# A change to a kernel

A Trainium2 kernel in Tile. Each change is traced through the code before it is run; then its result is given, and at the end why.

## The inputs

From the reference program:

~~~python
D_MODEL = 1024
BATCH = 1
SEQ = 512
DEPTH = 1
SB_HEADS = 8
SB_HEAD_DIM = 64
SB_WIDTH = SB_HEADS * SB_HEAD_DIM
Q_BLOCK = 128
CONV_WIDTH = D_MODEL // 2
CONV_K = 3
MEM_LEN = 256
MEM_HEADS = 4
MEM_HEAD_DIM = D_MODEL // MEM_HEADS
FFN_HIDDEN = -(-8 * D_MODEL // (3 * 256)) * 256
EPS = 1e-6
IN_SPLITS = (SB_WIDTH, SB_WIDTH, SB_WIDTH, CONV_WIDTH, CONV_WIDTH, CONV_WIDTH, D_MODEL, D_MODEL)
IN_WIDTH = sum(IN_SPLITS)
GRID_W = 64
CTX_LEN = 256
N_MIXERS = 2
N_MOD = 6
NORM_EPS = 1e-6
NA_HEADS = 16
NA_HEAD_DIM = D_MODEL // NA_HEADS
NA_WIN_H = 8
NA_WIN_W = 16
HY_FILTER_WIDTH = 64
HY_EMB_DIM = 33
HY_BANDS = (HY_EMB_DIM - 1) // 2
HY_SHORT_WIDTH = 3
HY_DECAY_TARGET = 1e-2
HY_SHORT_DECAY_PCT = 0.3
HY_LONG_DECAY_PCT = 1.5
D_FF = 2816
FFN_CONV_WIDTH = 3
_drawn_inputs = setup_inputs
def setup_inputs(seed=0):
    out = dict(first_inputs(seed))
    for name, value in second_inputs(seed + 1).items():
        if name != "x":
            out[name + "_2"] = value
    return out
def setup_inputs(seed=0):
    import zlib
    import numpy as np
    out = dict(_drawn_inputs(seed))
    spreads = {}
    factors = {'norm_mem_q': 8.0,
     'norm_mem_kv': 7.546,
     'l0_norm1_2': 8.0,
     'l0_na_q_gain_2': 8.0,
     'l0_na_k_gain_2': 8.0,
     'l0_na_rpb_2': 8.0,
     'l0_ffn_conv_b_2': 29.532,
     'l0_norm2_2': 7.713}
    for name, (base, spread) in spreads.items():
        noise = np.random.default_rng([zlib.crc32(name.encode()), seed]).standard_normal(out[name].shape)
        drawn = base * np.exp(spread * noise) if base else spread * noise
        out[name] = __import__('jax').numpy.asarray(drawn.astype(out[name].dtype))
    for name, factor in factors.items():
        out[name] = (out[name] * factor).astype(out[name].dtype)
    return out
~~~

## The kernel

This version passes the check below. Parts that the changes do not touch are left out, as marked.

~~~python
import contextlib
import numpy as np
import concourse.bacc as bacc
import concourse.bass as bass
import concourse.tile as tile
from concourse import mybir
from concourse.bass_utils import run_bass_kernel_spmd
F32 = mybir.dt.float32
F32R = mybir.dt.float32r
AF = mybir.ActivationFunctionType
ALU = mybir.AluOpType
AX = mybir.AxisListType
PSUM = bass.MemoryType.PSUM
D = 1024
KT = 8
T = 512
HID = 2816
NH = HID // 128
EPS = 1e-6
NEG = -1e30
VECS = [
    ("norm_mix", 8), ("norm_mem_q", 8), ("norm_mem_kv", 8), ("norm_ffn", 8), ("norm_final", 8),
    ("conv0", 4), ("conv1", 4), ("conv2", 4),
    ("norm1", 8), ("norm2", 8), ("c", 8), ("c_ctx", 8), ("b_mod", 48),
    ("qg", 1), ("kg", 1),
    ("cw0", 22), ("cw1", 22), ("cw2", 22), ("cb", 22),
]
VOFF = {}
_n = 0
for _name, _w in VECS:
    VOFF[_name] = (_n, _w)
    _n += _w
NVEC = _n
BANKS = {"lin": 3, "att": 4, "o": 1}
TAGS = {"x": 8, "mv": 16, "qk": 14, "v": 16, "A": 8, "P": 8, "pt": 6, "t": 9}
PACE = 2.29
PACE0 = 1.0
AHEAD = 3
LATE = 4
LAG = 2
STEP = 2
SB0 = 2.0
SB = 0.52
ADA_J = 2.6
ADA_M = 3.4
FILL = [("p", 1), ("p", 2), ("v", 1), ("p", 3), ("p", 4), ("v", 2), ("p", 5), ("p", 6), ("v", 3), ("p", 7)]
HIDDEN = ["qk"] * 7 + ["v"] * 4
def shape_constants():
    p = np.arange(128)
    ident = np.eye(128, dtype=np.float32)
    mean = np.full((128, 128), 1.0 / D, np.float32)
    block = np.where(p[:, None] // 64 == p[None, :] // 64, 1.0 / 64, 0.0).astype(np.float32)
    tri = np.where(p[:, None] >= p[None, :], -1.0, 0.0).astype(np.float32)
    neg = np.full((128, 128), -1.0, np.float32)
    emean = np.full((128, 128), EPS / D, np.float32)
    return np.concatenate([ident, mean, block, emean, tri, neg], axis=1)
def bias_index():
    pos = (np.arange(64) - 8) % 64
    queries = [np.arange(0, 16), np.arange(16, 32), np.arange(48, 64)]
    keys = [pos[0:32], pos[16:48], np.r_[pos[0:16], pos[48:64]]]
    blocks = []
    for qc, kc in zip(queries, keys):
        qc, kc = np.repeat(qc, 8)[:, None], np.repeat(kc, 8)[None, :]
        r = np.arange(8)
        qr, kr = np.tile(r, 16)[:, None], np.tile(r, 32)[None, :]
        start = np.clip(qc - 8, 0, 48)
        inside = (kc >= start) & (kc < start + 16)
        blocks.append(np.where(inside, (kr - qr + 7) * 31 + (kc - qc + 15), 15 * 31))
    return np.concatenate(blocks, axis=1)
def stationary(w):
    k, m = w.shape
    return w.reshape(k // 128, 128, m // 128, 128).transpose(2, 0, 1, 3)
def chunks(tiles):
    t = tiles.reshape(-1, 8, 128, 128)
    return np.ascontiguousarray(t.transpose(0, 2, 1, 3).reshape(-1, 128, 1024))
def moving(w, width, kper):
    k, m = w.shape
    t = w.reshape(k // (128 * kper), kper, 128, m // width, width).transpose(3, 0, 2, 1, 4)
    return np.ascontiguousarray(t.reshape(-1, 128, kper * width))
def feature_major(a):
    return np.ascontiguousarray(a.T.reshape(KT, 128, -1))
def layout(inp):
    g = {n: np.asarray(a) for n, a in inp.items()}
    out = {"x": feature_major(g["x"][0]), "mem": feature_major(g["mem"][0]), "ctx": feature_major(g["ctx_2"][0])}
    w_in = g["w_in"][0]
    s_in = stationary(w_in)
    out["w_qk"] = chunks(np.stack([s_in[0:4], s_in[4:8]], axis=1))
    out["w_v"] = moving(w_in[:, 1024:1536], 512, 2)
    out["w_conv"] = chunks(np.stack([s_in[12:16], s_in[20:24], s_in[16:20]], axis=1))
    out["w_gb"] = chunks(s_in[32:40])
    out["w_gate"] = chunks(np.concatenate(
        [stationary(g["w_branch_b"][0]), s_in[24:32], stationary(g["w_branch_a"][0])], axis=1))
    out["w_mix"] = chunks(stationary(g["w_mix_out"][0]))
    out["w_mem_q"] = chunks(stationary(g["w_mem_q"][0]))
    out["w_mem_k"] = chunks(stationary(g["w_mem_kv"][0][:, :1024]))
    out["w_mem_v"] = moving(g["w_mem_kv"][0][:, 1024:], 512, 2)
    out["w_mem_o"] = chunks(stationary(g["w_mem_o"][0]))
    def ffn_in(w):
        s = stationary(w)
        return chunks(np.stack([s[:NH], s[NH:]], axis=1))
    def ffn_out(w):
        s = stationary(w)
        return chunks(np.stack([s[:, :11], s[:, 11:]], axis=0))
    out["w_f1i"] = ffn_in(g["w_ffn_in"][0])
    out["w_f1o"] = ffn_out(g["w_ffn_out"][0])
    out["w_mod"] = np.ascontiguousarray(g["l0_w_mod_2"].reshape(8, 128, 6, 1024).transpose(2, 0, 1, 3))
    qkv = g["l0_na_w_qkv_2"]
    s_qkv = stationary(qkv)
    out["w_nqk"] = chunks(np.stack([s_qkv[8:16], s_qkv[0:8]], axis=1))
    out["w_nv"] = moving(qkv[:, 2048:], 256, 4)
    s_o = stationary(g["l0_na_w_o_2"])
    out["w_no"] = chunks(np.concatenate([s_o[:, :6].reshape(48, 128, 128), s_o[:, 6:].reshape(16, 128, 128)]))
    out["w_f2i"] = ffn_in(g["l0_ffn_w_up_2"])
    out["w_f2o"] = ffn_out(g["l0_ffn_w_down_2"])
    rpb = g["l0_na_rpb_2"].reshape(16, 15 * 31)
    rpb = np.concatenate([rpb, np.full((16, 1), NEG, np.float32)], axis=1)
    out["bias"] = np.ascontiguousarray(rpb[:, bias_index()])
    cw, cw2 = g["conv_w"][0], g["l0_ffn_conv_w_2"]
    vec = {
        "norm_mix": g["norm_mix"], "norm_mem_q": g["norm_mem_q"], "norm_mem_kv": g["norm_mem_kv"],
        "norm_ffn": g["norm_ffn"], "norm_final": g["norm_final"],
        "conv0": cw[0], "conv1": cw[1], "conv2": cw[2],
        "norm1": g["l0_norm1_2"], "norm2": g["l0_norm2_2"], "c": g["c_2"], "c_ctx": g["c_ctx_2"],
        "b_mod": g["l0_b_mod_2"],
        "qg": np.concatenate([g["l0_na_q_gain_2"]] * 2), "kg": np.concatenate([g["l0_na_k_gain_2"]] * 2),
        "cw0": cw2[0], "cw1": cw2[1], "cw2": cw2[2], "cb": g["l0_ffn_conv_b_2"],
    }
    out["vec"] = np.ascontiguousarray(
        np.concatenate([vec[n].reshape(w, 128).T for n, w in VECS], axis=1))
    out["const"] = shape_constants()
    return out
class Body:
    def __init__(self, tc, i, o, pools):
        self.tc, self.nc, self.i, self.o = tc, tc.nc, i, o
        self.cp, self.mp, self.wp, self.sp, self.pp, self.dp = pools
        self.turn = 0
        self.lin_tags = ["lin", "att"]
    def t(self, tag, dt=F32, cols=512):
        return self.mp.tile([128, cols], dt, tag=tag, bufs=TAGS[tag], padded_shape=[128, 512], name=tag)
    def small(self, cols):
        return self.sp.tile([128, cols], F32, tag="sm", bufs=24, padded_shape=[128, 8], name="sm")
    def bank(self, tag):
        return self.pp.tile([128, 512], F32, tag=tag, bufs=BANKS[tag], name=tag)
    def lin(self):
        self.turn += 1
        return self.bank(self.lin_tags[self.turn % len(self.lin_tags)])
    def att(self):
        return self.bank("att")
    def vec(self, name, j=0):
        a, w = VOFF[name]
        return self.V[:, a + j:a + j + 1]
    def mm(self, out, lhs, rhs, start, stop):
        return self.nc.tensor.matmul(out, lhs, rhs, start=start, stop=stop, skip_group_check=True)
    def chunk(self, src):
        nc = self.nc
        raw = self.wp.tile([128, 1024], F32, tag="raw", bufs=2, name="raw")
        nc.sync.dma_start(raw, src)
        wh = self.wp.tile([128, 1024], F32R, tag="wh", bufs=3, name="wh")
        nc.scalar.copy(wh, raw)
        wl = self.wp.tile([128, 1024], F32R, tag="wl", bufs=3, name="wl")
        nc.vector.tensor_sub(wl, raw, wh.bitcast(F32))
        return wh, wl
    def spread(self, src, tag):
        nc = self.nc
        raw = self.wp.tile([128, 1024], F32, tag="raw", bufs=2, name="raw")
        nc.sync.dma_start(raw, src)
        res = []
        for e in range(2):
            hi, lo = self.split(raw[:, e * 512:e * 512 + 512], tag)
            res += [(hi[:, s:s + 128], lo[:, s:s + 128]) for s in range(0, 512, 128)]
        return res
    def stream(self, name, ahead=False):
        src = self.i[name]
        state = {"c": -1, "w": None, "n": 0}
        if ahead:
            state["c"], state["w"] = 0, self.chunk(src[0])
        def nxt():
            c, off = divmod(state["n"], 8)
            if c != state["c"]:
                state["c"], state["w"] = c, self.chunk(src[c])
            state["n"] += 1
            s = slice(off * 128, off * 128 + 128)
            return state["w"][0][:, s], state["w"][1][:, s]
        return nxt
    def three(self, out, w, m, start, stop):
        (wh, wl), (mh, ml) = w, m
        self.mm(out, wh, mh, start, False)
        self.mm(out, wh, ml, False, False)
        self.mm(out, wl, mh, False, stop)
    def linear(self, nxt, mv, n=512):
        P = self.lin()
        for k in range(len(mv)):
            self.three(P[:, :n], nxt(), mv[k], k == 0, k == len(mv) - 1)
        return P
    def split(self, src, tag, n=512):
        nc = self.nc
        hi = self.t(tag, F32R, n)
        nc.scalar.copy(hi, src)
        lo = self.t(tag, F32R, n)
        nc.vector.tensor_sub(lo, src, hi.bitcast(F32))
        return hi, lo
    def split_scaled(self, src, col, tag, n=512):
        nc = self.nc
        hi = self.t(tag, F32R, n)
        nc.scalar.activation(hi, src, AF.Copy, scale=col)
        lo = self.t(tag, F32R, n)
        nc.vector.scalar_tensor_tensor(out=lo, in0=src, scalar=col, in1=hi.bitcast(F32),
                                       op0=ALU.mult, op1=ALU.subtract)
        return hi, lo
    def m2rstd(self, v, out, tmp, eps=EPS):
        nc = self.nc
        nc.scalar.activation(out, v, AF.Ln, bias=self.eps if eps == EPS else self.eps2)
        nc.scalar.activation(out, out, AF.Exp, scale=-0.5)
        last = nc.scalar.activation(tmp, out, AF.Square)
        nc.vector.scalar_tensor_tensor(out=tmp, in0=v, scalar=eps, in1=tmp, op0=ALU.add, op1=ALU.mult)
        nc.vector.scalar_tensor_tensor(out=out, in0=tmp, scalar=-3.0, in1=out, op0=ALU.add, op1=ALU.mult)
        return last
    def sumsq(self, tiles, n=512, cols=None):
# ... lines 219 to 231 left out
    def mean(self, acc, n=512):
        V = self.att()
        self.mm(V[:, :n], self.c_mean, acc, True, True)
        return V[:, :n]
    def rstd(self, v, n=512, tag="t", eps=EPS, last=False):
        nc = self.nc
        r = self.t(tag, F32, n)
        tmp = self.t("t", F32, n)
        norm = self.m2rstd(v, r, tmp, eps)
        nc.vector.tensor_scalar(r, r, -0.5, None, op0=ALU.mult)
        return (r, norm) if last else r
    def after(self, later, earlier):
        self.tc.add_manual_dep(later.ins, earlier.ins.name,
                               mybir.DependencyInfo(mybir.DependencyClass.NoSync, mybir.DependencyReason.DATA),
                               reason="table order")
    def tables(self):
        self.tc.keep_in_program_order(self.nc.scalar.preload_act_table_set("natural_log_exp_and_others"))
    def setup(self):
        nc, i = self.nc, self.i
        eps = self.cp.tile([128, 1], F32, name="eps")
        nc.vector.memset(eps, EPS)
        self.eps = eps
        start = self.cp.tile([128, 1], F32, name="start")
        nc.scalar.copy(start, eps)
        self.tables()
        self.V = self.cp.tile([128, NVEC], F32, name="V")
        nc.sync.dma_start(self.V, i["vec"])
        self.X = []
        for k in range(KT):
# ... lines 261 to 263 left out
            if k == 0:
                self.w_qk = self.stream("w_qk", True)
        eps2 = self.cp.tile([128, 1], F32, name="eps2")
        nc.vector.memset(eps2, EPS * EPS)
        self.eps2 = eps2
        ones = self.cp.tile([128, 1], F32, name="ones")
        nc.vector.memset(ones, 1.0)
        self.ones = ones
        g = self.cp.tile([128, 2], F32, name="g")
# ... lines 273 to 275 left out
        self.mods = self.cp.tile([128, 64], F32, name="mods")
    def constants(self):
        nc, i = self.nc, self.i
        C = self.cp.tile([128, 512], F32, name="C")
        nc.sync.dma_start(C, i["const"][:, 0:512])
        S = self.t("t", F32, 256)
        nc.sync.dma_start(S, i["const"][:, 512:768])
        self.ident, self.c_mean, self.c_block, self.c_emean = (C[:, j:j + 128] for j in range(0, 512, 128))
        R = self.cp.tile([128, 256], F32R, name="R")
        nc.scalar.copy(R, S)
        self.tri, self.neg = R[:, 0:128], R[:, 128:256]
    def adaln(self):
        nc = self.nc
        late = None
        for v in range(6):
            srcs = [(0, 0)] + ([(1, 48)] if v < 2 else [])
            for half in range(2):
                accs = [self.t("pt") for _ in srcs]
                for k in range(KT):
                    if k == LATE and late:
                        self.adaln_columns(*late)
                    w = self.t("t")
# ... lines 298 to 308 left out
    def adaln_columns(self, v, half, srcs, accs):
        nc = self.nc
        b = VOFF["b_mod"][0] + v * 8 + half * 4
        for (src, off), acc in zip(srcs, accs):
            P = self.att()
            for j in range(4):
                nc.tensor.transpose(P[:, j * 128:j * 128 + 128], acc[:, j * 128:j * 128 + 128], self.ident)
            o = off + v * 8 + half * 4
            m = self.mods[:, o:o + 4]
            nc.vector.tensor_reduce(m, P.rearrange("p (j k) -> p j k", j=4), axis=AX.X, op=ALU.add)
            nc.vector.tensor_add(m, m, self.V[:, b:b + 4])
    def mod(self, v, k, ctx=False):
        o = (48 if ctx else 0) + v * 8 + k
        return self.mods[:, o:o + 1]
# ... lines 323 to 350 left out
    def causal(self, a):
        self.nc.gpsimd.affine_select(out=a, in_=a, pattern=[[1, 128]], compare_op=ALU.is_gt, fill=0.0, base=0,
                                     channel_multiplier=-1)
    def sb_values(self, h, st, oacc):
        nc = self.nc
        z, sp = st["z"], st["sp"]
        O = self.bank("o")
        parts = []
        def apply(kb):
            v = self.SV[kb][h // 4][:, (h % 4) * 128:(h % 4) * 128 + 128]
            for n, a in enumerate(parts[kb]):
                self.mm(O[:, kb * 128:512], v, a, kb == 0 and n == 0, n == 1)
        for kb in (3, 2, 1, 0):
            for kk in range(kb, 4):
# ... lines 365 to 385 left out
    def fold(self, O, oacc, odd):
        nc = self.nc
        tmp = self.t("t")
        nc.scalar.copy(tmp[0:64], O[64:128])
        nc.vector.tensor_add(oacc[odd * 64:odd * 64 + 64], O[0:64], tmp[0:64])
    def stacks(self, hi, lo, n, tag, both):
        nc = self.nc
        res = []
        for e in range(2):
            s = slice(e * 64, e * 64 + 64)
            if both:
                a, b = self.t(tag, F32R, n), self.t(tag, F32R, n)
                for half in range(2):
                    d = slice(half * 64, half * 64 + 64)
                    nc.sync.dma_start(a[d].bitcast(F32), hi[s].bitcast(F32))
                    nc.sync.dma_start(b[d].bitcast(F32), lo[s].bitcast(F32))
                res.append((a, b))
            else:
                a = self.t(tag, F32R, n)
                nc.sync.dma_start(a[0:64].bitcast(F32), hi[s].bitcast(F32))
                nc.sync.dma_start(a[64:128].bitcast(F32), lo[s].bitcast(F32))
                res.append(a)
        return res
    def mix(self):
        nc, i = self.nc, self.i
        mv = [self.split_scaled(self.X[k], self.vec("norm_mix", k), "mv") for k in range(KT)]
        w_qk = self.w_qk
        self.lin_tags = ["lin"]
        def q_unit(dst, P=None):
            if P is None:
                P = self.linear(w_qk, mv)
            q = self.t("t")
            nc.vector.scalar_tensor_tensor(out=q, in0=P, scalar=0.125, in1=r, op0=ALU.mult, op1=ALU.mult)
            dst["q"] = self.stacks(*self.split(q, "t"), 512, "qk", True)
        def k_unit(dst, P=None):
            if P is None:
                P = self.linear(w_qk, mv)
            k = self.t("t")
            nc.vector.tensor_mul(k, P, r)
            dst["k"] = self.stacks(*self.split(k, "t"), 512, "qk", False)
        pairs = [{} for _ in range(4)]
        Pq = self.linear(w_qk, mv)
        Pk = self.linear(w_qk, mv)
        self.constants()
        wv = [self.chunk(i["w_v"][0])]
        r = self.rstd(self.mean(self.sumsq(self.X)))
        q_unit(pairs[0], Pq)
        k_unit(pairs[0], Pk)
        Pc = self.att()
        for tt in range(4):
            nc.tensor.transpose(Pc[:, tt * 128:tt * 128 + 128], r[:, tt * 128:tt * 128 + 128], self.ident)
        rc = self.small(4)
        nc.vector.tensor_copy(rc, Pc[:, 0:512:128])
        Ps = [self.bank(t) for t in ("lin", "att", "att", "att")]
        for c in range(4):
            wh, wl = wv.pop() if wv else self.chunk(i["w_v"][c])
            for kk in range(2):
                k = c * 2 + kk
                s = slice(kk * 512, kk * 512 + 512)
                for tt in range(4):
                    ts = slice(tt * 128, tt * 128 + 128)
                    self.three(Ps[tt], (mv[k][0][:, ts], mv[k][1][:, ts]), (wh[:, s], wl[:, s]), k == 0, k == 7)
        self.SV = []
        for tt in range(4):
            both = []
            for g in range(2):
                V = self.t("v", F32R)
# ... lines 453 to 463 left out
        def conv_units(j):
            P = self.linear(w_conv, mv)
# ... lines 466 to 468 left out
            P = self.linear(w_conv, mv)
# ... lines 470 to 477 left out
            P = self.linear(w_conv, mv)
# ... lines 479 to 482 left out
        def fill_units():
            for pair in range(4):
                if pair < 3:
                    q_unit(pairs[pair + 1])
                    yield
                    k_unit(pairs[pair + 1])
                    yield
                yield from conv_units(pair)
                if pair < 3:
                    yield
            for j in range(KT):
                P = self.linear(w_gb, mv)
# ... lines 495 to 501 left out
        def scores(h):
            p = pairs[h // 2]
            state[h] = {}
            return self.sb_scores(p["k"][h % 2], *p["q"][h % 2], state[h])
        for _ in scores(0):
            pass
        due = [0]
        def pace(n):
            due[0] += n
            while due[0] > 0 and next(fill, 0) is None:
                due[0] -= 1
        pace(SB0)
        for h in range(8):
            if h % 2 == 0:
                o = self.t("t")
            a = scores(h + 1) if h < 7 else iter(())
            for _ in self.sb_values(h, state.pop(h), o):
                next(a, None)
                pace(SB)
            for _ in a:
                pass
            if h % 2:
                oa.append(self.split(o, "v"))
        for _ in fill:
            pass
        self.lin_tags = ["lin", "att"]
        self.memory_norm()
        for j, m in enumerate(mb):
# ... lines 530 to 534 left out
        for j in range(KT):
            m = mb[j]
            P = self.linear(w_gate, yb)
            nc.vector.tensor_mul(m, P, m)
            P = self.linear(w_gate, mv)
# ... lines 540 to 542 left out
            P = self.linear(w_gate, oa)
# ... lines 544 to 552 left out
        for j in range(KT):
            P = self.linear(w_mix, merged)
            nc.vector.tensor_add(self.X[j], self.X[j], P)
    def memory_norm(self):
        nc, i = self.nc, self.i
        M = []
# ... lines 559 to 575 left out
    def memory(self):
# ... lines 577 to 580 left out
        K = []
        for j in range(KT):
            P = self.linear(w_k, mm, 256)[:, :256]
# ... lines 584 to 589 left out
        MV = [[None] * 2 for _ in range(2)]
        for half in range(2):
            Ps = [self.lin() for _ in range(2)]
            for c in range(4):
                wh, wl = self.chunk(i["w_mem_v"][half * 4 + c])
                for kk in range(2):
                    k = c * 2 + kk
                    s = slice(kk * 512, kk * 512 + 512)
                    for tt in range(2):
                        ts = slice(tt * 128, tt * 128 + 128)
                        self.three(Ps[tt], (mm[k][0][:, ts], mm[k][1][:, ts]), (wh[:, s], wl[:, s]), k == 0, k == 7)
            for tt in range(2):
                MV[tt][half] = self.split(Ps[tt], "v")
# ... lines 603 to 607 left out
        def query(h):
            q = []
            for d in range(2):
                P = self.linear(w_q, xq)
                t = self.t("t")
                nc.vector.scalar_tensor_tensor(out=t, in0=P, scalar=0.0625, in1=r, op0=ALU.mult, op1=ALU.mult)
                q.append(self.split(t, "qk"))
            qs_[h] = q
        def scores(h):
            q = qs_.pop(h)
            S = [self.att(), self.att()]
            for qb in range(4):
                dst = S[qb // 2][:, qb % 2 * 256:qb % 2 * 256 + 256]
                qs = slice(qb * 128, qb * 128 + 128)
                for d in range(2):
                    self.three(dst, (q[d][0][:, qs], q[d][1][:, qs]), K[h * 2 + d], d == 0, d == 1)
            Pr = []
            for b in range(2):
# ... lines 626 to 640 left out
        def values(h):
            Pr = Pr_.pop(h)
            PT = []
            for kt in range(2):
                P = self.att()
# ... lines 646 to 650 left out
            for d in range(2):
                P = self.att()
                for kt in range(2):
                    c0 = h % 2 * 256 + d * 128
                    vh, vl = MV[kt][h // 2]
                    self.three(P, (vh[:, c0:c0 + 128], vl[:, c0:c0 + 128]), PT[kt], kt == 0, kt == 1)
                os_.append(self.split(P, "A" if h < 2 else "qk"))
        self.lin_tags = ["lin"]
        query(0)
        query(1)
# ... lines 661 to 666 left out
        values(3)
        self.lin_tags = ["lin", "att"]
        w_o = self.stream("w_mem_o")
        for j in range(KT):
            P = self.linear(w_o, os_)
            nc.vector.tensor_add(self.X[j], self.X[j], P)
    def ffn1(self):
        self.tables()
        nc = self.nc
        xf = [self.split_scaled(self.X[k], self.vec("norm_ffn", k), "mv") for k in range(KT)]
        r, norm = self.rstd(self.mean(self.sumsq(self.X)), last=True)
        self.silu_c = self.cp.tile([128, 16], F32, name="silu_c")
        a, _ = VOFF["c"]
        self.after(nc.scalar.activation(self.silu_c, self.V[:, a:a + 16], AF.Silu), norm)
        w_i, w_o = self.stream("w_f1i"), self.stream("w_f1o")
        ada = self.adaln()
        due = [0.0]
        def pace(us):
            due[0] += us
            while due[0] > 0:
                due[0] -= next(ada, due[0])
        for half in range(2):
            hid = []
            for j in range(11):
                tag = HIDDEN[j]
                P = self.linear(w_i, xf)
                g = self.t("t")
                nc.vector.tensor_mul(g, P, r)
                nc.scalar.activation(g, g, AF.Silu)
                P = self.linear(w_i, xf)
                nc.vector.tensor_mul(g, g, r)
                nc.vector.tensor_mul(g, P, g)
                hid.append(self.split(g, tag))
                pace(ADA_J)
            if half:
                for _ in ada:
                    pass
                self.tables()
                acc, acc2 = self.t("pt"), self.t("pt")
            for m in range(KT):
                P = self.linear(w_o, hid)
                x = self.X[m]
                nc.vector.tensor_add(x, x, P)
                pace(ADA_M)
                if half:
                    for a, s in ((acc2, self.vec("norm_final", m)), (acc, 1.0)):
                        if m == 0:
                            nc.scalar.activation(a, x, AF.Square, scale=s)
                        else:
                            q = self.t("t")
                            nc.scalar.activation(q, x, AF.Square, scale=s)
                            nc.vector.tensor_add(a, a, q)
            if not half:
                self.context()
        self.acc, self.acc2 = acc, acc2
    def context(self):
        self.tables()
        nc, i = self.nc, self.i
        scale1 = self.cp.tile([128, 16], F32, name="scale1")
        a = VOFF["norm1"][0]
        nc.vector.scalar_tensor_tensor(out=scale1[:, 8:16], in0=self.mods[:, 56:64], scalar=1.0,
                                       in1=self.V[:, a:a + 8], op0=ALU.add, op1=ALU.mult)
        nc.vector.scalar_tensor_tensor(out=scale1[:, 0:8], in0=self.mods[:, 8:16], scalar=1.0,
                                       in1=self.V[:, a:a + 8], op0=ALU.add, op1=ALU.mult)
        b = VOFF["norm_final"][0]
        nc.vector.scalar_tensor_tensor(out=scale1[:, 0:8], in0=scale1[:, 0:8], scalar=-0.5,
                                       in1=self.V[:, b:b + 8], op0=ALU.mult, op1=ALU.mult)
        Cx = []
        for k in range(0, KT, 2):
            t = self.t("P")
            for e in range(2):
                nc.sync.dma_start(t[:, e * 256:e * 256 + 256], i["ctx"][k + e])
                Cx.append(t[:, e * 256:e * 256 + 256])
        rm = self.rstd(self.mean(self.sumsq(Cx, 256), 256), 256)
        hc = []
        for k in range(KT):
            nc.vector.scalar_tensor_tensor(out=Cx[k], in0=Cx[k], scalar=scale1[:, 8 + k:9 + k], in1=rm,
                                           op0=ALU.mult, op1=ALU.mult)
            if k % 2 == 0:
                hi2, lo2 = self.t("A", F32R), self.t("A", F32R)
            s = slice(k % 2 * 256, k % 2 * 256 + 256)
            nc.scalar.activation(hi2[:, s], Cx[k], AF.Identity, bias=self.mod(0, k, True))
            nc.vector.scalar_tensor_tensor(out=lo2[:, s], in0=Cx[k], scalar=self.mod(0, k, True),
                                           in1=hi2[:, s].bitcast(F32), op0=ALU.add, op1=ALU.subtract)
            hc.append((hi2[:, s], lo2[:, s]))
        self.hc, self.scale1 = hc, scale1
    def neighbourhood(self):
        self.tables()
        nc, i = self.nc, self.i
        hc, scale1 = self.hc, self.scale1
        def group_weights(g):
            return self.chunk(i["w_nv"][g * 2]), self.chunk(i["w_nv"][g * 2 + 1])
        w_qk = self.stream("w_nqk")
        pairs = [{} for _ in range(8)]
        groups = [{} for _ in range(4)]
        groups[0]["w"] = group_weights(0)
        pairs[0]["w"] = [w_qk() for _ in range(KT)]
        V = self.att()
        self.mm(V, self.c_mean, self.acc2, True, False)
        self.mm(V, self.c_emean, self.acc, False, True)
        r1 = self.t("t")
        self.m2rstd(V, r1, self.t("t"), EPS * EPS)
        hn = []
        scaled = {}
        for k in range(1, KT, 2):
            scaled[k] = self.t("P")
            nc.scalar.activation(scaled[k], self.X[k], AF.Copy, scale=scale1[:, k:k + 1])
        for k in range(KT):
            t = self.t("t")
            for c0, c1 in ((0, 56), (56, 64)):
                j0 = (c0 + 8) % 64
                tv = t[:, j0 * 8:(j0 + c1 - c0) * 8].rearrange("p (c r) -> p c r", r=8)
                xv, rv = (a.rearrange("p (r c) -> p c r", r=8)[:, c0:c1] for a in (scaled.get(k, self.X[k]), r1))
                if k in scaled:
                    nc.gpsimd.tensor_mul(tv, xv, rv)
                else:
                    nc.vector.scalar_tensor_tensor(out=tv, in0=xv, scalar=scale1[:, k:k + 1], in1=rv,
                                                   op0=ALU.mult, op1=ALU.mult)
            hi, lo = self.t("mv", F32R), self.t("mv", F32R)
            nc.scalar.activation(hi, t, AF.Identity, bias=self.mod(0, k))
            nc.vector.scalar_tensor_tensor(out=lo, in0=t, scalar=self.mod(0, k), in1=hi.bitcast(F32),
                                           op0=ALU.add, op1=ALU.subtract)
            hn.append((hi, lo))
        def headnorm(P, n, gcol, turn=0):
            a, b = self.t("t", F32, n), self.t("t", F32, n)
            nc.scalar.activation(a, P[:, :n], AF.Square)
            V = self.att()[:, :n]
            self.mm(V, self.c_block, a, True, True)
            self.m2rstd(V, b, a)
            for d0, d1, s0 in ((0, n - turn, turn), (n - turn, n, 0))[:2 if turn else 1]:
                nc.vector.scalar_tensor_tensor(out=a[:, d0:d1], in0=P[:, s0:s0 + d1 - d0], scalar=gcol,
                                               in1=b[:, s0:s0 + d1 - d0], op0=ALU.mult, op1=ALU.mult)
            return self.split(a, "t", n)
        def weights():
            return [w_qk() for _ in range(KT)]
        def kc_unit(p):
            P = self.lin()
            for k in range(KT):
                self.three(P[:, :256], p["w"][k], hc[k], k == 0, k == KT - 1)
                if k % STEP == STEP - 1 and k < KT - 1:
                    yield 0.36 * STEP
            hi, lo = headnorm(P, 256, self.kg)
            c2 = self.t("qk", F32R)
            p["c"] = [c2[:, 0:256], c2[:, 256:512]]
            for e in range(2):
                s = slice(e * 64, e * 64 + 64)
                nc.sync.dma_start(p["c"][e][0:64].bitcast(F32), hi[s].bitcast(F32))
                nc.sync.dma_start(p["c"][e][64:128].bitcast(F32), lo[s].bitcast(F32))
            yield 0.36 * STEP
        def k_unit(p):
            P = self.lin()
            for k in range(KT):
                self.three(P, p["w"][k], hn[k], k == 0, k == KT - 1)
                if k % STEP == STEP - 1 and k < KT - 1:
                    yield 0.72 * STEP
            p["k"] = self.stacks(*headnorm(P, 512, self.kg), 512, "qk", False)
            yield 0.72 * STEP
        def q_unit(p):
            P = self.lin()
            for k in range(KT):
                self.three(P, w_qk(), hn[k], k == 0, k == KT - 1)
                if k % STEP == STEP - 1 and k < KT - 1:
                    yield 0.72 * STEP
            p["q"] = self.stacks(*headnorm(P, 512, self.qg, 64), 512, "qk", True)
            yield 0.72 * STEP
        def v_unit(g, n):
            d = groups[g]
            if n == 0:
                if "w" not in d:
                    d["w"] = group_weights(g)
                d["v"] = []
            src, tt = (hc, n) if n < 2 else (hn, n - 2)
            P = self.lin()[:, 0:256]
            ts = slice(tt * 128, tt * 128 + 128)
            for k in range(KT):
                w = d["w"][k // 4]
                s = slice(k % 4 * 256, k % 4 * 256 + 256)
                self.three(P, (src[k][0][:, ts], src[k][1][:, ts]), (w[0][:, s], w[1][:, s]), k == 0, k == 7)
                if k % STEP == STEP - 1 and k < KT - 1:
                    yield 0.33 * STEP
            V = self.t("v", F32R)
            v4 = V.rearrange("p (h two d) -> p h two d", h=4, two=2)
            sv = P.rearrange("p (h d) -> p h d", h=4)
            nc.scalar.copy(v4[:, :, 0, :], sv)
            nc.vector.tensor_sub(v4[:, :, 1, :], sv, v4[:, :, 0, :].bitcast(F32))
            d["v"].append(V)
            yield 0.33 * STEP
        def outer(a):
            return a.rearrange("p (a s) -> p a s", s=128)[:, 0:4:3, :]
        def soft(h, st):
            p = pairs[h // 2]
            (Q1, Q2), K, KC = p["q"][h % 2], p["k"][h % 2], p["c"][h % 2]
            b01 = self.t("v")
            nc.sync.dma_start(b01, i["bias"][h, :, 0:512])
            b3 = self.t("v", F32, 256)
            nc.sync.dma_start(b3, i["bias"][h, :, 512:768])
            bias = [b01[:, 0:256], b01[:, 256:512], b01[:, 256:512], b3]
            m, nm, mc, ss = (self.small(4) for _ in range(4))
            st["P"] = []
            for b in range(4):
                A = self.att()
                keys = K[:, b * 128:b * 128 + 256] if b < 3 else outer(K)
                for dst, kv in ((A[:, 256:512], KC), (A[:, 0:256], keys)):
                    self.mm(dst, Q1[:, b * 128:b * 128 + 128], kv, True, False)
                    self.mm(dst, Q2[:, b * 128:b * 128 + 128], kv, False, True)
                mb, mcb, nmb, sb = (x[:, b:b + 1] for x in (m, mc, nm, ss))
                nc.vector.tensor_reduce(mcb, A[:, 256:512], axis=AX.X, op=ALU.max)
                nc.vector.tensor_tensor_reduce(out=A[:, 0:256], in0=A[:, 0:256], in1=bias[b], op0=ALU.add,
                                               op1=ALU.max, scale=1.0, scalar=mcb, accum_out=mb)
                nc.vector.tensor_scalar(nmb, mb, -1.0, None, op0=ALU.mult)
                P = self.t("P")
                nc.scalar.activation(P, A, AF.Exp, bias=nmb, accum_out=sb)
                nc.vector.reciprocal(sb, sb)
                nc.vector.tensor_scalar(P, P, sb, None, op0=ALU.mult)
                st["P"].append(P)
                yield
        def apply(h, st, oacc):
            P0, P1, P2, P3 = st["P"]
            V = groups[h // 4]["v"]
            def c(p, j):
                return p[:, j * 128:j * 128 + 128]
            O = self.bank("o")
            plan = [
                ([c(p, 2) for p in st["P"]], [(V[0], O, 0)]),
                ([c(p, 3) for p in st["P"]], [(V[1], O, 0)]),
                ([c(P0, 0), c(P3, 0), c(P0, 1), c(P1, 0)], [(V[2], outer(O), 0), (V[3], O[:, 0:256], 256)]),
                ([c(P1, 1), c(P2, 0), c(P2, 1), c(P3, 1)], [(V[4], O[:, 128:384], 0), (V[5], O[:, 256:512], 256)]),
            ]
            first, late = True, None
            for part in plan + [None]:
                if part:
                    P = self.att()
                    for j, a in enumerate(part[0]):
                        nc.tensor.transpose(P[:, j * 128:j * 128 + 128], a, self.ident)
                    done = (self.split(P, "pt"), part[1])
                if late:
                    pt, uses = late
                    n = 512 // len(uses)
                    for v, dst, p0 in uses:
                        v = v[:, (h % 4) * 128:(h % 4) * 128 + 128]
                        for a in pt:
                            self.mm(dst, v, a[:, p0:p0 + n], first, False)
                            first = False
                late = done
                if part:
                    yield
            self.fold(O, oacc, h % 2)
            yield
        for unit in (v_unit(0, 0), v_unit(0, 1), kc_unit(pairs[0]), v_unit(0, 2), v_unit(0, 3), v_unit(0, 4),
                     v_unit(0, 5), k_unit(pairs[0]), q_unit(pairs[0])):
            for _ in unit:
                pass
        self.lin_tags = ["lin"]
        rf = self.rstd(self.mean(self.acc))
        spill = self.dp.tile([KT, 128, 512], F32, name="spill")
        for k in range(KT):
            nc.scalar.activation(self.X[k], self.X[k], AF.Copy, scale=self.vec("norm_final", k))
            nc.gpsimd.tensor_mul(self.X[k], self.X[k], rf)
            nc.sync.dma_start(spill[k], self.X[k])
        def pair_units(pair):
            p = pairs[pair]
            p["w"] = weights()
            yield from kc_unit(p)
            yield from k_unit(p)
            yield from q_unit(p)
        def group_units(g):
            for n in range(6):
                yield from v_unit(g, n)
        w_o = self.stream("w_no")
        os_, heads = [], []
        self.X = []
        def out_units():
            while len(os_) < 6:
                if len(heads) > len(os_):
                    os_.append(self.split(heads[len(os_)], "mv"))
                else:
                    yield 0.7
            for j in range(KT):
                x = self.t("x")
                nc.sync.dma_start(x, spill[j])
                self.X.append(x)
                P = self.lin()
                for k in range(6):
                    self.three(P, w_o(), os_[k], k == 0, k == 5)
                    yield 0.65
                self.residual(P, j, slice(0, 64))
        def fill_units():
            for kind, n in FILL:
                yield from (pair_units if kind == "p" else group_units)(n)
            yield from out_units()
        fill = fill_units()
        state = {}
        due = [0.0]
        def pace(us):
            due[0] += us
            while due[0] > 0:
                cost = next(fill, None)
                if cost is None:
                    break
                due[0] -= cost
        def start(h):
            state[h] = {}
            return soft(h, state[h])
        for _ in start(0):
            pace(PACE0)
        for h in range(16):
            if h % 2 == 0:
                o = self.t("x")
            a = start(h + 1) if h < 15 else iter(())
            for _ in apply(h, state.pop(h), o):
                next(a, None)
                pace(PACE)
            for _ in a:
                pass
            if h % 2:
                heads.append(o)
        for _ in fill:
            pass
        os_ = [self.split(o, "mv") for o in heads[6:]]
        self.lin_tags = ["lin", "att"]
        w = self.spread(i["w_no"][6], "qk") + self.spread(i["w_no"][7], "qk")
        self.w_last, self.o_last = w, os_
    def residual(self, P, j, cols):
        xv = self.X[j].rearrange("p (r c) -> p c r", r=8)[:, cols]
        self.nc.vector.scalar_tensor_tensor(out=xv, in0=P.rearrange("p (c r) -> p c r", r=8), scalar=self.mod(2, j),
                                            in1=xv, op0=ALU.mult, op1=ALU.add)
    def half(self, a, h):
        return a.rearrange("p (r c) -> p r c", r=8)[:, :, h * 32:h * 32 + 32]
    def rows(self, a):
        return a.rearrange("p (r c) -> p r c", r=8)
    def ffn2(self):
        nc = self.nc
        scale2 = self.cp.tile([128, 8], F32, name="scale2")
        a = VOFF["norm2"][0]
        nc.vector.scalar_tensor_tensor(out=scale2, in0=self.mods[:, 32:40], scalar=1.0, in1=self.V[:, a:a + 8],
                                       op0=ALU.add, op1=ALU.mult)
        nc.vector.tensor_scalar(scale2, scale2, -0.5, None, op0=ALU.mult)
        hf = [(self.t("mv", F32R), self.t("mv", F32R)) for _ in range(KT)]
        w_i, w_o = self.stream("w_f2i"), self.stream("w_f2o")
        first = [([w_i() for _ in range(KT)], self.lin()) for _ in range(AHEAD)]
        def begin(n, h):
            w, P = first[n]
            for k in range(KT):
                self.three(self.half(P, h), w[k], [self.half(a, h) for a in hf[k]], k == 0, k == KT - 1)
        def project(h):
            s = slice(h * 256, h * 256 + 256)
            acc = [self.t("pt", F32, 256) for _ in range(2)]
            for n, j in enumerate(range(KT) if h == 0 else (4, 5, 6, 7, 0, 1, 2, 3)):
                P = self.lin()[:, 0:256]
                for k in range(2):
                    self.three(P, self.w_last[j * 2 + k], [o[:, s] for o in self.o_last[k]], k == 0, k == 1)
                self.residual(P, j, slice(h * 32, h * 32 + 32))
                q = acc[n] if n < 2 else self.t("t", F32, 256)
                nc.scalar.activation(self.rows(q), self.half(self.X[j], h), AF.Square)
                if n > 1:
                    (nc.gpsimd if n % 2 else nc.vector).tensor_add(acc[n % 2], acc[n % 2], q)
                yield
            V = self.att()[:, 0:256]
            for n in range(2):
                self.mm(V, self.c_mean, acc[n], n == 0, n == 1)
            norms.append(self.t("t", F32, 256))
            self.m2rstd(V, norms[h], self.t("t", F32, 256))
        def normalise(h):
            r = norms[h]
            for k in range(KT):
                t = self.t("t", F32, 256)
                tv = self.rows(t)
                if k % 2:
                    nc.scalar.activation(tv, self.half(self.X[k], h), AF.Copy, scale=scale2[:, k:k + 1])
                    nc.gpsimd.tensor_mul(t, t, r)
                else:
                    nc.vector.scalar_tensor_tensor(out=tv, in0=self.half(self.X[k], h), scalar=scale2[:, k:k + 1],
                                                   in1=self.rows(r), op0=ALU.mult, op1=ALU.mult)
                hi, lo = (self.half(a, h) for a in hf[k])
                nc.scalar.activation(hi, tv, AF.Identity, bias=self.mod(3, k))
                nc.vector.scalar_tensor_tensor(out=lo, in0=tv, scalar=self.mod(3, k), in1=hi.bitcast(F32),
                                               op0=ALU.add, op1=ALU.subtract)
                yield
        norms = []
        for _ in project(0):
            pass
        a = normalise(0)
        for _ in project(1):
            next(a)
        for _ in a:
            pass
        for n in range(AHEAD):
            begin(n, 0)
        for _ in normalise(1):
            pass
        for n in range(AHEAD):
            begin(n, 1)
        first = [P for _, P in first]
        for half in range(2):
            hid = []
            for jj in range(11):
                j = half * 11 + jj
                A, P = (first.pop(0) if first else self.linear(w_i, hf) for _ in range(2))
                g = self.t("t")
                nc.scalar.activation(g, P, AF.Identity, scale=self.vec("cw1", j), bias=self.vec("cb", j))
                nc.vector.scalar_tensor_tensor(out=g[:, 1:], in0=P[:, :511], scalar=self.vec("cw0", j),
                                               in1=g[:, 1:], op0=ALU.mult, op1=ALU.add)
                nc.vector.scalar_tensor_tensor(out=g[:, :511], in0=P[:, 1:], scalar=self.vec("cw2", j),
# ... lines 1070 to 1073 left out
            for m in range(KT):
                P = self.linear(w_o, hid)
# ... lines 1076 to 1079 left out
def body(tc, nc, i, o, stages=("mix", "memory", "ffn1", "neighbourhood", "ffn2")):
    with contextlib.ExitStack() as st:
        pools = [st.enter_context(tc.tile_pool(name=n, bufs=1)) for n in ("cp", "mp", "wp", "sp")]
        pools.append(st.enter_context(tc.tile_pool(name="pp", bufs=1, space=PSUM)))
        pools.append(st.enter_context(tc.tile_pool(name="dp", bufs=1, space=bass.MemoryType.DRAM)))
        b = Body(tc, i, o, pools)
        b.setup()
        for s in stages:
            getattr(b, s)()
        if stages[-1] != "ffn2":
            for k in range(KT):
                nc.sync.dma_start(o["y"][k], b.X[k])
def kernel(**inputs):
    arrays = layout(inputs)
    nc = bacc.Bacc("TRN2", target_bir_lowering=False, num_devices=1)
    i = {n: nc.dram_tensor(n, a.shape, mybir.dt.from_np(a.dtype), kind="ExternalInput").ap()
         for n, a in arrays.items()}
    o = {"y": nc.dram_tensor("y", (KT, 128, T), F32, kind="ExternalOutput").ap()}
    with tile.TileContext(nc) as tc:
        body(tc, nc, i, o)
    r = run_bass_kernel_spmd(nc, [arrays], core_ids=[0])
    y = np.asarray(r.results[0]["y"])
    return np.ascontiguousarray(y.reshape(D, T).T).reshape(1, T, D)
~~~

## The check

Each version is built for the chip and then run in the instruction-level simulator with its race detector on. The run must end, and the outputs must be finite and agree with the reference within bounds. A version can fail by a data race, a semaphore race, a deadlock, NaN or inf, wrong values, a read of memory that it has not written, or a refusal by the build. The simulator fills memory that was never written with NaN and refuses most reads of bytes that still belong to an earlier tile. Tile gives a tile its slot at its first write; tiles of one tag take their slots in the order in which the code first writes them, while other ready work may be reordered; a deadlock over slots is found when the kernel is built.

## Change 1, to the kernel above

~~~diff
--- before.py
+++ after.py
@@ -33,12 +33,12 @@
 NVEC = _n
 BANKS = {"lin": 3, "att": 4, "o": 1}
 TAGS = {"x": 8, "mv": 16, "qk": 14, "v": 16, "A": 8, "P": 8, "pt": 6, "t": 9}
-PACE = 2.29
+PACE = 2.35
 PACE0 = 1.0
 AHEAD = 3
 LATE = 4
 LAG = 2
-STEP = 2
+STEP = 4
 SB0 = 2.0
 SB = 0.52
 ADA_J = 2.6
~~~

### Trace

1. The diff, in order:
 - `PACE` 2.29 → 2.35: the budget that `pace(PACE)` adds at each `apply` yield in `neighbourhood`.
 - `STEP` 2 → 4: yield granularity in `kc_unit`, `k_unit`, `q_unit`, `v_unit`.
 - No shape, operand or bank changes. What moves is code order, hence the first-write order of tags `v`, `t`, `x` and bank `att`.

2. `STEP` costs. `k % STEP == STEP - 1 and k < KT - 1` yielded at k=1,3,5 and now yields at k=3 only, each unit also ending with one yield. `kc_unit` was 4×0.72 and is 2×1.44 = 2.88. `k_unit` and `q_unit` stay 5.76, `v_unit` stays 2.64. A pair costs 14.4 and a group 15.84, as before. From `FILL`, starts are p1 0, p2 14.4, v1 28.8, p3 44.64, p4 59.04, v2 73.44, p5 89.28, p6 103.68, v3 118.08, p7 133.92, `out_units` 148.32.

3. Budget. `start(0)` yields four times at `PACE0` = 4.0. `apply` yields five times a head: four parts, then one after `fold`. After n paces D = 4 + 2.35n. A fill step runs once D exceeds the cost yielded so far.

4. Could a producer now come too late (a missing `p["c"]` or `V[5]`)? D is larger at every n, and the coarser yield points are a subset of the old ones, so fill is never behind its former position. This closes.

5. Is `qk` (14 slots, 7 tiles a pair) overrun? Pair q's `c2` is emitted when D > start + 1.44, and it is enough that pair q-2's readers come before it; they end with `soft(2(q-2)+1)` at n = 10(q-2)+4. For p2 it is n=6 against 4; p4, 25 against 24; p6, 44 against 44, where `next(a, None)` precedes `pace(PACE)`; p7, 56 against 54. Every reader is already in the code.

6. Is `v` (16 slots) overrun? Group 1's tiles come at n=12 to 17 while group 0 lives to n=20: 12 tiles plus at most 4 bias tiles. Group 2 comes at n=31 to 36, after group 0 is gone; group 3 at n=50 to 55, after group 1 is gone at n=40. It fits.

7. The `x` tag has 8 slots. The old X tiles leave after `nc.sync.dma_start(spill[k], self.X[k])`. Each pair of heads takes one `o = self.t("x")`, first written in `fold`. `out_units` takes eight more through `nc.sync.dma_start(x, spill[j])`; these stay in `self.X` through `ffn2`.

8. When does `out_units` start? D > 148.32 gives n=62, in head 12. Head 11 ended at n=60, so `heads` holds six, all six are split at once into `mv`, and no 0.7 stall is spent. Their six `x` slots become free.

9. Tile x_j is emitted when D > 148.32 + 3.9j, from six yields of 0.65. x0 comes at n=62, x1 at n=64 (D=154.4 > 152.22). The seventh head tile, o6, is first written in head 12's fold, before pace 65. The last head tile, o7, is first written in head 14's fold. Head 14 owns n=71 to 75, and the fold lies between paces 74 and 75.

10. Which side of that fold does x7 fall on? Its threshold is 148.32 + 27.3 = 175.62. D(73) = 175.55, not enough; D(74) = 177.9, so x7's DMA is emitted at pace 74, before the fold. At 2.29, D(74) = 173.46 and D(75) = 175.75, so x7 followed o7's fold.

11. First writes of the tag now run x0, x1, o6, x2 … x6, x7, o7. Through x6 with o6, eight slots are full. x7 can still get one: o6's split after the loop is independent work, has `mv` room (12 + 4 = 16), and may move ahead to release o6. Then x0 to x7 hold all eight, and o7 has none.

12. Can any x_j be released before o7? `project` in `ffn2` reads `self.X[j]` in `residual` after a matmul on `self.o_last`, and `o_last` includes the split of o7. So o7 waits for an X release, X's readers wait on o7's split. The cycle is closed. In the old order o7 came ninth, took o6's slot, was split and freed it for x7.

13. Part of `ffn2` is left out, but those lines lie after `project`, so they cannot release X earlier. The arithmetic fixes the order on every schedule, so the forecast is a slot deadlock found at build.

Verdict before the run: it deadlocks (chance of passing: 4 in 100).

### Result

The version deadlocked.

~~~text
DeadlockException: Deadlock detected!
Tile x_11281 (needed by I-11451, InstTensorTensor from kernel.py::390) is waiting for a slot of tag 'x' (without tag= or offset=, a tile's tag is its name) of pool 'mp' (bufs=8); all of that tag's slots are held by x_10975, x_11051, x_11086, x_11167, x_11237, x_11272, x_11354, x_11430.
Tile wh_12000 (needed by I-12001, InstTensorCopy from kernel.py::159) is waiting for a slot of tag 'wh' (without tag= or offset=, a tile's tag is its name) of pool 'wp' (bufs=3); all of that tag's slots are held by wh_11560, wh_11567, wh_11574.
Tile o_11459 (needed by I-11478, InstMatmult from kernel.py::153) is waiting for a slot of tag 'o' (without tag= or offset=, a tile's tag is its name) of pool 'pp' (bufs=1); all of that tag's slots are held by o_11282.
Tile lin_11643 (needed by I-11644, InstMatmult from kernel.py::153) is waiting for a slot of tag 'lin' (without tag= or offset=, a tile's tag is its name) of pool 'pp' (bufs=3); all of that tag's slots are held by lin_11581, lin_11599, lin_11621.
Tile pt_11496 (needed by I-11497, InstTensorCopy from kernel.py::198) is waiting for a slot of tag 'pt' (without tag= or offset=, a tile's tag is its name) of pool 'mp' (bufs=6); all of that tag's slots are held by pt_11465, pt_11467, pt_11474, pt_11476, pt_11485, pt_11487.
Tile raw_12070 (needed by I-12071, InstDMACopy from kernel.py::157) is waiting for a slot of tag 'raw' (without tag= or offset=, a tile's tag is its name) of pool 'wp' (bufs=2); all of that tag's slots are held by raw_11998, raw_12039.
Tile att_11654 (needed by I-11655, InstMatmult from kernel.py::153) is waiting for a slot of tag 'att' (without tag= or offset=, a tile's tag is its name) of pool 'pp' (bufs=4); all of that tag's slots are held by att_11491, att_11590, att_11610, att_11632.
If the tiles on a line above must be live at the same time, raise bufs= for their tag or give some of them another tag.
  line 1098, in kernel: with tile.TileContext(nc) as tc:
~~~

## Trying a fix

Steps 10 to 12 found it: x_11281, the waiting tile, is o7, needed by `fold`'s `tensor_add`; the eight holders, x_10975 to x_11430, are x0 to x7. `PACE` 2.35 set it off. The last two head tiles need slots outside tag `x`; `A` is idle by then.

~~~diff
--- before.py
+++ after.py
@@ -972,5 +972,5 @@
         for h in range(16):
             if h % 2 == 0:
-                o = self.t("x")
+                o = self.t("x" if h < 12 else "A")
             a = start(h + 1) if h < 15 else iter(())
             for _ in apply(h, state.pop(h), o):
~~~

Heads 12 to 15 now accumulate in `A`, so x0 to x7 fit the eight `x` slots beside no head tile. The eight `A` tiles of `hc` have their last readers in `v_unit` of group 3 and `kc_unit` of pair 7, both emitted before head 12. No space is added and both changed constants stay. The remaining risk is a second slot wait after the loop, which the first deadlock may have hidden; the printed order there is otherwise unchanged. Chance of passing: 90 in 100.

The patched version passed the check.

The run confirms that both constants of the change work once heads 12 to 15 use `A`; it was not run on a chip. The patch cures the fault and gives up no part of the change. The tries' "last two head tiles need slots" says too much: x7 displaced one tile, and moving head 14's alone was not run.

## Why change 1 failed

Tile serves one tag's first writes in code order, so a tile that comes after eight held ones must not be what releases them. `self.X` keeps its tiles until `ffn2`, whose `residual` waits on `self.o_last`. Before the change only the pace kept x7 behind head 14's `fold`. With the patch, heads 0 to 11 still precede x0 in `out_units`, and the later heads no longer use `x`.

On a chip. The build stops while the instructions are being ordered, so no program exists and nothing reaches a chip.

The trace in hindsight. Step 10 decided the case: D(74) passes x7's threshold by 2.28 before the fold, where at 2.29 it fell 2.16 short. The 0.07 by which D(73) falls short decides nothing, since x7 at pace 73 would also precede the fold. Steps 11 and 12 turned that order into the cycle that the build reported.

The message also bears out step 11: the holders are x0 to x7, so head 12's tile had already given up its slot. Step 13 allowed for unprinted lines of `ffn2`; the patched version left them as they were and passed.

Steps 5 and 6 gave no waiting line for `qk` or `v`. `STEP` leaves the unit totals and x7's threshold unchanged, so the arithmetic puts the fault on `PACE`; neither constant was run alone.

To carry over. When a change alters the order of code that shares a tag, recount which tile of that tag is first written when the slots are full. Then check whether any holder can be released without the tile that is waiting.
